# A change to a kernel

A Trainium2 kernel in Tile for eight cores. Each change is traced through the code before it is run; then its result is given, and at the end why.

## The reference

~~~python
import jax, jax.numpy as jnp
from jax import lax
import numpy as np
D_MODEL = 1024
BATCH = 1
SEQ = 1024
DEPTH = 1
N_META = 16
D_MIX = D_MODEL
HEAD_DIM = 64
D_ATTN = D_MIX // 2
N_ATTN_HEADS = D_ATTN // HEAD_DIM
D_CONV = D_MIX - D_ATTN
N_CONV_GROUPS = D_CONV // HEAD_DIM
CONV_WIDTH = 3
D_FF = 4 * D_MODEL
Q_BLOCK = 128
EPS = 1e-5
NEG_INF = -1e30
D_IN_PROJ = 3 * D_ATTN + N_ATTN_HEADS + 3 * D_CONV
kernel_name = "hymba_fox_shortconv_block"
def rms_norm(x, g):
    xf = x.astype(jnp.float32)
    y = xf * lax.rsqrt(jnp.mean(xf * xf, axis=-1, keepdims=True) + EPS)
    return (y * g.astype(jnp.float32)).astype(x.dtype)
def head_rms_norm(y, n_groups, g):
    b, l, c = y.shape
    yf = y.astype(jnp.float32).reshape(b, l, n_groups, c // n_groups)
    yf = yf * lax.rsqrt(jnp.mean(yf * yf, axis=-1, keepdims=True) + EPS)
    return (yf.reshape(b, l, c) * g.astype(jnp.float32)).astype(y.dtype)
def forgetting_attention(q, k, v, log_f):
    L = q.shape[1]
    cum = jnp.cumsum(log_f.astype(jnp.float32), axis=1).transpose(0, 2, 1)
    scale = HEAD_DIM ** -0.5
    n_blocks = (L - N_META) // Q_BLOCK
    bounds = [(0, N_META)] + [(N_META + i * Q_BLOCK, N_META + (i + 1) * Q_BLOCK)
                              for i in range(n_blocks)]
    outs = []
    for lo, hi in bounds:
        qb, kb, vb = q[:, lo:hi], k[:, :hi], v[:, :hi]
        s = jnp.einsum('bqhd,bkhd->bhqk', qb, kb,
                       preferred_element_type=jnp.float32) * scale
        decay = cum[:, :, lo:hi, None] - cum[:, :, None, :hi]
        causal = jnp.arange(hi)[None, :] <= jnp.arange(lo, hi)[:, None]
        s = jnp.where(causal, s + decay, NEG_INF)
        p = jax.nn.softmax(s, axis=-1)
        outs.append(jnp.einsum('bhqk,bkhd->bqhd', p.astype(vb.dtype), vb))
    return jnp.concatenate(outs, axis=1)
def causal_depthwise_conv(u, w):
    L = u.shape[1]
    up = jnp.pad(u, ((0, 0), (CONV_WIDTH - 1, 0), (0, 0)))
    y = w[0] * up[:, 0:L]
    for kk in range(1, CONV_WIDTH):
        y = y + w[kk] * up[:, kk:kk + L]
    return y
def setup_float32(seed: int = 0) -> dict:
    key = jax.random.key(0)
    ks = jax.random.split(key, 14)
    f32 = jnp.float32
    x = jax.random.normal(ks[0], (BATCH, SEQ, D_MODEL), f32)
    meta_tokens = jax.random.normal(ks[1], (N_META, D_MODEL), f32)
    norm_mix_g = 1.0 + 0.02 * jax.random.normal(ks[2], (DEPTH, D_MODEL), f32)
    w_in = jax.random.normal(ks[3], (DEPTH, D_MODEL, D_IN_PROJ), f32) * D_MODEL ** -0.5
    b_f = (jnp.linspace(1.0, 6.0, N_ATTN_HEADS, dtype=f32)[None, :]
           + 0.1 * jax.random.normal(ks[4], (DEPTH, N_ATTN_HEADS), f32))
    conv_w = jax.random.normal(ks[5], (DEPTH, CONV_WIDTH, D_CONV), f32) * CONV_WIDTH ** -0.5
    out_norm_g = 1.0 + 0.02 * jax.random.normal(ks[6], (DEPTH, D_MIX), f32)
    w_out = jax.random.normal(ks[7], (DEPTH, D_MIX, D_MODEL), f32) * D_MIX ** -0.5
    norm_mlp_g = 1.0 + 0.02 * jax.random.normal(ks[8], (DEPTH, D_MODEL), f32)
    w_ff1 = jax.random.normal(ks[9], (DEPTH, D_MODEL, D_FF), f32) * D_MODEL ** -0.5
    w_ff2 = jax.random.normal(ks[10], (DEPTH, D_FF, D_MODEL), f32) * D_FF ** -0.5
    final_norm_g = 1.0 + 0.02 * jax.random.normal(ks[11], (D_MODEL,), f32)
    return {"x": x, "meta_tokens": meta_tokens, "norm_mix_g": norm_mix_g, "w_in": w_in,
            "b_f": b_f, "conv_w": conv_w, "out_norm_g": out_norm_g, "w_out": w_out,
            "norm_mlp_g": norm_mlp_g, "w_ff1": w_ff1, "w_ff2": w_ff2,
            "final_norm_g": final_norm_g}
def reference_float32(x, meta_tokens, norm_mix_g, w_in, b_f, conv_w, out_norm_g, w_out,
              norm_mlp_g, w_ff1, w_ff2, final_norm_g):
    B = x.shape[0]
    meta = jnp.broadcast_to(meta_tokens.astype(x.dtype)[None], (B, N_META, D_MODEL))
    h = jnp.concatenate([meta, x], axis=1)
    L = h.shape[1]
    split_at = [D_ATTN, 2 * D_ATTN, 3 * D_ATTN, 3 * D_ATTN + N_ATTN_HEADS,
                3 * D_ATTN + N_ATTN_HEADS + D_CONV, 3 * D_ATTN + N_ATTN_HEADS + 2 * D_CONV]
    for layer in range(DEPTH):
        xn = rms_norm(h, norm_mix_g[layer])
        proj = jnp.einsum('bld,de->ble', xn, w_in[layer])
        q, k, v, f_logit, b_gate, c_gate, u = jnp.split(proj, split_at, axis=-1)
        log_f = jax.nn.log_sigmoid(f_logit.astype(jnp.float32) + b_f[layer].astype(jnp.float32))
        hs = (B, L, N_ATTN_HEADS, HEAD_DIM)
        y_attn = forgetting_attention(q.reshape(hs), k.reshape(hs), v.reshape(hs), log_f)
        y_attn = y_attn.reshape(B, L, D_ATTN)
        y_conv = b_gate * causal_depthwise_conv(c_gate * u, conv_w[layer].astype(u.dtype))
        y = jnp.concatenate([head_rms_norm(y_attn, N_ATTN_HEADS, out_norm_g[layer, :D_ATTN]),
                             head_rms_norm(y_conv, N_CONV_GROUPS, out_norm_g[layer, D_ATTN:])],
                            axis=-1)
        h = h + jnp.einsum('ble,ed->bld', y, w_out[layer])
        hn = rms_norm(h, norm_mlp_g[layer])
        a = jnp.square(jax.nn.relu(jnp.einsum('bld,df->blf', hn, w_ff1[layer])))
        h = h + jnp.einsum('blf,fd->bld', a, w_ff2[layer])
    h = rms_norm(h, final_norm_g)
    return h[:, N_META:]
_drawn_inputs = setup_float32
def setup_float32(seed=0):
    import zlib
    import numpy as np
    out = dict(_drawn_inputs(seed))
    spreads = {}
    factors = {'out_norm_g': 3.647, 'norm_mlp_g': 3.935, 'final_norm_g': 2.827}
    for name, (base, spread) in spreads.items():
        noise = np.random.default_rng([zlib.crc32(name.encode()), seed]).standard_normal(out[name].shape)
        drawn = base * np.exp(spread * noise) if base else spread * noise
        out[name] = __import__('jax').numpy.asarray(drawn.astype(out[name].dtype))
    for name, factor in factors.items():
        out[name] = (out[name] * factor).astype(out[name].dtype)
    return out
def setup_inputs():
    return {k: jnp.asarray(v).astype(jnp.bfloat16) for k, v in setup_float32(0).items()}
def reference(**inputs):
    out = reference_float32(**{k: v.astype(jnp.float32) for k, v in inputs.items()})
    return jax.tree.map(lambda v: v.astype(jnp.bfloat16), out)
~~~

## The kernel

This version passes the check below. Parts that the changes do not touch are left out, as marked.

~~~python
from contextlib import ExitStack
import concourse.bass as bass
from concourse import mybir
from concourse.libnrt import PhysicalAddress, get_dma_mask_from_physical, logical_to_physical_core_id
BF = mybir.dt.bfloat16
F32 = mybir.dt.float32
ALU = mybir.AluOpType
ACTF = mybir.ActivationFunctionType
AX = mybir.AxisListType
NC = 8
RG = [list(range(NC))]
D = 1024
L = 1040
NM = 16
S = 1024
EPS = 1e-5
NEG = -1e30
def input_shard_spec():
    return {}
def kernel(tc, ins, outs):
    nc = tc.nc
    x, meta = ins["x"], ins["meta_tokens"]
# ... lines 23 to 25 left out
    V, A, T, G, SY = nc.vector, nc.scalar, nc.tensor, nc.gpsimd, nc.sync
    pid = SY.partition_id()
    with (
        tc.manual_schedule(),
        tc.tile_pool(name="const", bufs=1) as cp,
        tc.tile_pool(name="psS", bufs=2, space=bass.MemoryType.PSUM) as pS,
        tc.tile_pool(name="psM", bufs=2, space=bass.MemoryType.PSUM) as pM,
        tc.tile_pool(name="psB", bufs=4, space=bass.MemoryType.PSUM) as pB,
        tc.tile_pool(name="wts", bufs=1) as wp,
        tc.tile_pool(name="mid", bufs=1) as mp,
    ):
        def pss(shape, dt=F32):
            return pS.tile(shape, dt, name="pss", tag="S")
        def psm(shape, dt=F32):
            return pM.tile(shape, dt, name="psm", tag="M")
        def psb(shape, dt=F32):
            return pB.tile(shape, dt, name="psb", tag="B")
        warm = cp.tile([128, 512], BF, name="warm")
        V.memset(warm[:], 1.0)
        epsf = cp.tile([128, 1], F32, name="epsf")
        V.memset(epsf[:], EPS)
        def rsq(o, i, scale, bias):
            A.activation(o, i, ACTF.Ln, scale=scale, bias=bias)
            A.activation(o, o, ACTF.Exp, scale=-0.5)
        A.preload_act_table_set("natural_log_exp_and_others")
        w1s = wp.tile([128, 8, 4096], BF, name="w1s")
        w2s = wp.tile([128, 16, 1024], BF, name="w2s")
        qT = mp.tile([128, S], BF, name="qT")
        kT = mp.tile([128, L], BF, name="kT")
        cS = mp.tile([128, L], BF, name="cS")
        cu = mp.tile([128, L], BF, name="cu")
        bS = mp.tile([128, S], BF, name="bS")
        vS = mp.tile([128, 9, 65], BF, name="vS")
        yT = [mp.tile([128, 512], BF, name=f"yT{h}") for h in range(2)]
        yall = [mp.tile([128, 8, 64], BF, name=f"yall{h}") for h in range(2)]
        xres = [mp.tile([128, 512], BF, name=f"xres{h}") for h in range(2)]
        hb = [mp.tile([128, 512], BF, name=f"hb{h}") for h in range(2)]
        h1 = [mp.tile([128, 512], F32, name=f"h1{h}") for h in range(2)]
        hnT = [mp.tile([128, 8, 64], BF, name=f"hnT{h}") for h in range(2)]
        gfin = mp.tile([128, 512], BF, name="gfin")
        gfinq = mp.tile([128, 256], BF, name="gfinq")
        aT = mp.tile([128, 32, 128], BF, name="aT")
        gmix = cp.tile([128, 8], BF, name="gmix")
        gmlp = cp.tile([128, 8], BF, name="gmlp")
        gout = cp.tile([128, 1], BF, name="gout")
        bfb = cp.tile([128, 8], BF, name="bfb")
        cw = cp.tile([128, 3], BF, name="cw")
        wf = cp.tile([128, 8, 8], BF, name="wf")
        with (
            tc.tile_pool(name="early", bufs=1) as ep,
            tc.tile_pool(name="work", bufs=2) as kp,
            ExitStack() as stack,
        ):
            xTc = [ep.tile([128, 8, 256], BF, name=f"xT{c}") for c in range(4)]
            win = ep.tile([128, 8, 3, 128], BF, name="win")
            x0 = ep.tile([128, D], BF, name="x0")
            xm = ep.tile([16, D], BF, name="xm")
            xo = ep.tile([128, 8, 128], BF, name="xo")
            xmT = ep.tile([128, 8, 16], BF, name="xmT")
            vT = ep.tile([64, L], BF, name="vT")
            xn = [ep.tile([128, D], BF, name=f"xn{m}") for m in range(2)]
            wo = ep.tile([128, 8, 1024], BF, name="wo")
            def after(d, prev):
                tc.add_manual_dep(d.ins, prev.ins.name,
                                  mybir.DependencyInfo(mybir.DependencyClass.Sync, mybir.DependencyReason.DATA),
                                  reason="pace")
            wi = w_in[0].rearrange("(k p) e -> p k e", p=128)
            A.dma_start(out=gmix[:], in_=ins["norm_mix_g"][0].rearrange("(k p) -> p k", p=128))
            A.dma_start(out=xm[:], in_=meta[:, :])
            A.dma_start(out=bfb[:], in_=ins["b_f"][0:1, :].partition_broadcast(128).rearrange("p a b -> p (a b)"))
            SY.dma_start(out=x0[:], in_=x[0, bass.ds(pid * 128, 128), :])
            SY.dma_start(out=wf[:], in_=wi[:, :, 1536:1544])
            def load_win(s, b):
                return SY.dma_start(out=win[:, :, s, 64 * b:64 * b + 64], in_=wi[:, :, bass.ds(pid * 64 + 512 * s + 1544 * b, 64)])
            for s, b in ((0, 0), (0, 1), (1, 0), (1, 1), (2, 0)):
                load_win(s, b)
            queue = []
            def weights(out, in_):
                d = SY.dma_start(out=out, in_=in_)
                if len(queue) >= 4:
                    after(d, queue[-4])
                queue.append(d)
                return d
            w1r = w1[0].rearrange("(k p) f -> p k f", p=128)
            w2r = w2[0].rearrange("(k p) f -> p k f", p=128)
            def later_loads(trigger):
                d = load_win(2, 1)
                after(d, trigger)
                d = SY.dma_start(out=cw[64:128, :], in_=ins["conv_w"][0, :, bass.ds(pid * 64, 64)].rearrange("a p -> p a"))
                og = ins["out_norm_g"][0].rearrange("(p a) -> p a", a=1)
                SY.dma_start(out=gout[0:64, :], in_=og[bass.ds(pid * 64, 64), :])
                SY.dma_start(out=gout[64:128, :], in_=og[bass.ds(pid * 64 + 512, 64), :])
                wo_r = w_out[0].rearrange("(h c p) n -> h p c n", h=2, p=64)
                for c in range(0, 8, 2):
                    for b in range(2):
                        weights(wo[64 * b:64 * b + 64, c:c + 2, :], wo_r[b][:, c:c + 2, :])
                SY.dma_start(out=gmlp[:], in_=ins["norm_mlp_g"][0].rearrange("(k p) -> p k", p=128))
                for b in range(2):
                    SY.dma_start(out=xres[0][64 * b:64 * b + 64, :], in_=x[0, bass.ds(pid * 64, 64), 512 * b:512 * b + 512])
                for q in range(4):
                    SY.dma_start(out=xres[1][32 * q:32 * q + 32, :].rearrange("t (u d) -> t u d", u=2),
                                 in_=x[0, bass.ds(pid * 64 + 512, 64), 256 * q:256 * q + 256].rearrange("(u t) d -> t u d", u=2))
                gf = ins["final_norm_g"].rearrange("(a d) -> a d", a=1)
                for b in range(2):
                    SY.dma_start(out=gfin[64 * b:64 * b + 64, :],
                                 in_=gf[:, 512 * b:512 * b + 512].partition_broadcast(64).rearrange("p a d -> p (a d)"))
                for q in range(4):
                    SY.dma_start(out=gfinq[32 * q:32 * q + 32, :],
                                 in_=gf[:, 256 * q:256 * q + 256].partition_broadcast(32).rearrange("p a d -> p (a d)"))
                for f0 in range(0, 4096, 512):
                    for k in range(0, 8, 2):
                        weights(w1s[:, k:k + 2, f0:f0 + 512], w1r[:, k:k + 2, f0:f0 + 512])
                for j in range(16):
                    weights(w2s[:, j:j + 1, :], w2r[:, j:j + 1, :])
            ident = cp.tile([128, 128], BF, name="ident")
            G.memset(ident[:], 0.0)
            G.affine_select(out=ident[:], in_=ident[:], compare_op=ALU.not_equal, fill=1.0,
                            base=0, pattern=[[-1, 128]], channel_multiplier=1)
            z = cp.tile([128, 2, 8], F32, name="z")
# ... lines 145 to 149 left out
            tri = cp.tile([128, 128], F32, name="tri")
# ... lines 151 to 153 left out
            onesf = cp.tile([128, 128], F32, name="onesf")
            G.memset(onesf[:], 1.0)
            gmixf = cp.tile([128, 8], F32, name="gmixf")
            V.tensor_copy(gmixf[:], gmix[:])
            bff = cp.tile([128, 8], F32, name="bff")
            V.tensor_copy(bff[:], bfb[:])
            pref = cp.tile([128, 9], F32, name="pref")
            V.memset(pref[:, 0:1], 0.0)
            zr = mp.tile([128, 8, 2], F32, name="zr")
            cc = stack.enter_context(tc.collective(
                replica_groups=RG, sems=7,
                shared_outs=[t[:] for t in xTc] + [zr[:], yall[0][:], yall[1][:]]))
            def warm_up(n):
                pw = psb([128, 512])
                for _ in range(n):
                    T.matmul(pw[:], lhsT=warm[:, 0:128], rhs=warm[:], start=True, stop=True)
            ss = [kp.tile([128, 2], F32, name=f"ss{m}") for m in range(2)]
            rs = [kp.tile([128, 1], F32, name=f"rs{m}") for m in range(2)]
            rows = [(x0, 128), (xm, 16)]
            def squares(m):
                src, n = rows[m]
                ja = kp.tile([128, 512], BF, name=f"ja{m}", tag="jk")
                jv = kp.tile([128, 512], BF, name=f"jv{m}", tag="jk")
                A.activation(ja[:n, :], src[:n, 0:512], ACTF.Square, accum_out=ss[m][:n, 0:1])
                V.scalar_tensor_tensor(jv[:n, :], src[:n, 512:1024], 1.0, src[:n, 512:1024],
                                       op0=ALU.mult, op1=ALU.mult, accum_out=ss[m][:n, 1:2])
            def inv_rms(m):
                src, n = rows[m]
                V.tensor_tensor(rs[m][:n, :], ss[m][:n, 0:1], ss[m][:n, 1:2], op=ALU.add)
                rsq(rs[m][:n, :], rs[m][:n, :], 1.0 / D, epsf[:n, :])
            warm_up(13)
            squares(1)
            squares(0)
            inv_rms(0)
            for h in range(2):
                V.tensor_scalar(xn[0][:, 512 * h:512 * h + 512], x0[:, 512 * h:512 * h + 512], rs[0][:, 0:1], None, op0=ALU.mult)
            triggers = []
            for h in range(2):
                tp = psm([128, 4, 128], BF)
                for k in range(4):
                    T.transpose(tp[:, k, :], xn[0][:, 512 * h + 128 * k:512 * h + 128 * k + 128], ident[:])
                V.tensor_tensor(xo[:, 4 * h:4 * h + 2, :], tp[:, 0:2, :],
                                gmixf[:, 4 * h:4 * h + 2].unsqueeze(2).broadcast_to([128, 2, 128]), op=ALU.mult)
                for k in range(2, 4):
                    A.activation(xo[:, 4 * h + k, :], tp[:, k, :], ACTF.Copy, scale=gmixf[:, 4 * h + k:4 * h + k + 1])
            for c in range(4):
                inc = cc.remote_dma_broadcast_einops(
                    xTc[c][:], xo[:, 2 * c:2 * c + 2, :].rearrange("p k t -> p (k t)"),
                    remote_sem=cc.sems[c], repeat="R p f -> S p R f")
                triggers.append(cc.last_trigger)
            warm_up(10)
            inv_rms(1)
            V.tensor_scalar(xn[1][:16, :], xm[:, :], rs[1][:16, 0:1], None, op0=ALU.mult)
            tpm = psm([128, 8, 16], BF)
            for k in range(8):
                T.transpose(tpm[:, k, :], xn[1][:16, 128 * k:128 * k + 128], ident[:16, :16])
            V.tensor_tensor(xmT[:], tpm[:], gmixf[:].unsqueeze(2).broadcast_to([128, 8, 16]), op=ALU.mult)
            later_loads(triggers[1])
            pf = psm([128, 2, 8])
            for k in range(8):
                T.matmul(pf[:, 0, :], lhsT=xo[:, k, :], rhs=wf[:, k, :], start=k == 0, stop=k == 7)
            warm_up(2)
            for k in range(8):
                T.matmul(pf[:16, 1, :], lhsT=xmT[:, k, :], rhs=wf[:, k, :], start=k == 0, stop=k == 7)
            V.tensor_tensor(z[:, 0, :], pf[:, 0, :], bff[:], op=ALU.add)
            V.tensor_tensor(z[:16, 1, :], pf[:16, 1, :], bff[:16, :], op=ALU.add)
            ab = cp.tile([128, 2, 8], F32, name="ab")
            A.activation(ab[:], z[:], ACTF.Abs)
            A.activation(ab[:], ab[:], ACTF.Exp, scale=-1.0)
            A.activation(ab[:], ab[:], ACTF.Ln, bias=1.0)
            V.tensor_scalar(z[:], z[:], -1.0, 0.0, op0=ALU.mult, op1=ALU.max)
            nl = cp.tile([128, 8, 2], F32, name="nl")
            V.tensor_tensor(nl[:].rearrange("p s t -> p t s"), z[:], ab[:], op=ALU.add)
            incz = cc.remote_dma_broadcast_einops(zr[:], nl[:].rearrange("p s t -> p (s t)"),
                                                  remote_sem=cc.sems[4], rearrange="R p (S t) -> S p R t")
            for c in range(4):
                cc.wait_inc(cc.sems[c], inc, acquire=[xTc[c][:]])
            cc.wait_inc(cc.sems[4], incz, acquire=[zr[:]])
            maskq = cp.tile([128, 128], BF, name="maskq")
            G.memset(maskq[:], 0.0)
            G.affine_select(out=maskq[:], in_=maskq[:], compare_op=ALU.is_ge, fill=NEG,
                            base=0, pattern=[[-1, 128]], channel_multiplier=1)
            maskk = cp.tile([128, 128], BF, name="maskk")
# ... lines 237 to 240 left out
            onesb = cp.tile([128, 64], BF, name="onesb")
            G.memset(onesb[:], 1.0)
            sqs = cp.tile([128, 1], F32, name="sqs")
            G.memset(sqs[:], 0.125)
            G.memset(sqs[64:65, :], EPS ** 0.5)
            nbias = cp.tile([128, 1], F32, name="nbias")
            G.memset(nbias[:], 0.0)
            G.memset(nbias[64:128, :], EPS)
            pairm = cp.tile([128, 128], F32, name="pairm")
# ... lines 250 to 253 left out
            quadm = cp.tile([128, 128], F32, name="quadm")
            G.memset(quadm[:], 0.0)
            for b in range(-96, 97, 32):
                G.affine_select(out=quadm[:], in_=quadm[:], compare_op=ALU.not_equal, fill=1.0,
                                base=b, pattern=[[-1, 128]], channel_multiplier=1)
            cwf = cp.tile([128, 3], F32, name="cwf")
            G.tensor_copy(cwf[64:128, :], cw[64:128, :])
            goutf = cp.tile([128, 1], F32, name="goutf")
            G.tensor_copy(goutf[:], gout[:])
            gmlpf = cp.tile([128, 8], F32, name="gmlpf")
            G.tensor_copy(gmlpf[:], gmlp[:])
            acc = [[psb([128, 512]) for h in range(2)] for s in range(2)] + [[pss([128, 512]) for h in range(2)]]
            def proj(c, s, h):
                for k in range(2):
                    T.matmul(acc[s][h][:].rearrange("p (r t) -> p r t", r=4), lhsT=win[:, 2 * c + k, s, :],
                             rhs=xTc[c][:, 4 * h:4 * h + 4, 128 * k:128 * k + 128],
                             start=c + k == 0, stop=c == 3 and k == 1)
            def proj_qk(c):
                for s in range(2):
                    for h in range(2):
                        proj(c, s, h)
            proj_qk(0)
            def proj_meta(ss):
                pmt = psm([128, 3, 16])
                for s in ss:
                    for k in range(8):
                        T.matmul(pmt[:, s, :], lhsT=win[:, k, s, :], rhs=xmT[:, k, :], start=k == 0, stop=k == 7)
                return pmt
            pmt = proj_meta([1])
            A.activation(kT[0:64, 0:16], pmt[0:64, 1, :], ACTF.Copy)
            V.tensor_copy(cS[64:128, 0:16], pmt[64:128, 1, :])
            proj_qk(1)
            proj_qk(2)
            nlf = cp.tile([128, 9], F32, name="nlf")
            V.tensor_copy(nlf[:, 0:1], zr[:, 0, 1:2])
            V.tensor_copy(nlf[:, 1:9], zr[:, :, 0])
            V.tensor_tensor_scan(pref[:, 1:9], onesf[:, 0:8], nlf[:, 0:8], 0.0, op0=ALU.mult, op1=ALU.add)
            pc = psm([128, 9])
            T.matmul(pc[:], lhsT=tri[:], rhs=nlf[:], start=True, stop=False)
            T.matmul(pc[:], lhsT=onesf[:], rhs=pref[:], start=False, stop=True)
            cum = cp.tile([128, 9], F32, name="cum")
            V.tensor_copy(cum[:], pc[:])
            csp = cp.tile([128, 9, 3], BF, name="csp")
# ... lines 297 to 318 left out
            nmx = cp.tile([128, 8, 3], F32, name="nmx")
            msp = cp.tile([128, 8], BF, name="msp")
            def neg_max(o, i):
                V.tensor_reduce(o, i, axis=AX.X, op=ALU.max, negate=True)
            def meta_max(h):
                pmm = psm([128, 4, 16])
                for i in range(4):
                    q0 = 512 * h + 128 * i
                    T.matmul(pmm[:, i, :], lhsT=qT[:, q0:q0 + 128], rhs=kT[:, 0:16], start=True, stop=True)
                neg_max(nmx[:, 4 * h:4 * h + 4, 1], pmm[:])
            def row_max(i):
                q = qT[:, 128 * i:128 * i + 128]
                nk = 128 * (i + 1)
                for lo in range(0, nk, 512):
                    ps = psm([128, 512]) if i < 4 else psb([128, 512])
                    n = min(512, nk - lo)
                    diag = lo + n == nk
                    T.matmul(ps[:, :n], lhsT=q, rhs=kT[:, 16 + lo:16 + lo + n], start=True, stop=not diag)
                    if diag:
                        T.matmul(ps[:, n - 128:n], lhsT=ident[:], rhs=maskq[:], start=False, stop=True)
                    neg_max(nmx[:, i, 0:1] if lo == 0 else nmx[:, i, 2:3], ps[:, :n])
            def max_join(h):
                V.tensor_reduce(msp[:, 4 * h:4 * h + 4], nmx[:, 4 * h:4 * h + 4, 0:2 + h], axis=AX.X, op=ALU.min)
            def max_rows(h):
                pt = psm([128, 512])
                for i in range(4):
                    T.matmul(pt[96:97, 128 * i:128 * i + 128], lhsT=msp[:, 4 * h + i:4 * h + i + 1], rhs=ident[:], start=True, stop=True)
                A.activation(qT[96:97, 512 * h:512 * h + 512], pt[96:97, :], ACTF.Copy)
            def v_tokens(h):
                pv = psm([128, 5, 64], BF)
                if h == 0:
                    T.transpose(pv[0:16, 0, :], vT[0:64, 0:16], ident[0:64, 0:64])
                for j in range(4):
                    c0 = 16 + 512 * h + 128 * j
                    T.transpose(pv[:, 1 + j, :], vT[0:64, c0:c0 + 128], ident[0:64, 0:64])
                if h == 0:
                    V.tensor_copy(vS[0:16, 0, 0:64], pv[0:16, 0, :])
                V.tensor_copy(vS[:, 1 + 4 * h:5 + 4 * h, 0:64], pv[:, 1:5, :])
            cs = slice(64, 128)
            t1 = [kp.tile([128, 512], BF, name=f"t1c{h}", bufs=1) for h in range(2)]
            t1g = [kp.tile([128, 512], F32, name=f"t1g{h}", bufs=1) for h in range(2)]
            t2c = [kp.tile([128, 512], BF, name=f"t2c{h}", bufs=1) for h in range(2)]
            def conv_vec(h, part):
                lo, t = 512 * h, t1[h][cs, :]
                if part == 0:
                    V.tensor_scalar(t, cu[cs, lo + 14:lo + 526], cwf[cs, 0:1], None, op0=ALU.mult)
                    V.scalar_tensor_tensor(t, cu[cs, lo + 15:lo + 527], cwf[cs, 1:2], t, op0=ALU.mult, op1=ALU.add)
                else:
                    V.scalar_tensor_tensor(t, cu[cs, lo + 16:lo + 528], cwf[cs, 2:3], t, op0=ALU.mult, op1=ALU.add)
                    V.tensor_tensor(t, t, bS[cs, lo:lo + 512], op=ALU.mult)
            def conv_sq(h):
                A.activation(t2c[h][cs, :], t1[h][cs, :], ACTF.Square, scale=0.125)
                G.tensor_scalar(t1g[h][cs, :], t1[h][cs, :], goutf[cs, 0:1], None, op0=ALU.mult)
            class Attend:
                def __init__(self, h):
                    self.h, self.q, self.n, self.p = h, 512 * h, 4 * h + 5, {}
                def geo(self, j):
                    if j == 0:
                        return 16, self.q, 0
                    return 128, max(self.q, 128 * (j - 1)), 16 + 128 * (j - 1)
                def s(self, j):
                    nk, q0, k0 = self.geo(j)
                    n = self.q + 512 - q0
                    diag = j > 4 * self.h
                    ps = psb([128, 512])
                    T.matmul(ps[:nk, :n], lhsT=kT[:, k0:k0 + nk], rhs=qT[:, q0:q0 + n], start=True, stop=not diag)
                    if diag:
                        T.matmul(ps[:, 0:128], lhsT=ident[:], rhs=maskk[:], start=False, stop=True)
                    p = kp.tile([128, 512], BF, name="p", bufs=3)
                    A.activation(p[:nk, :n], ps[:nk, :n], ACTF.Exp)
                    self.p[j] = p
                def pv(self, j):
                    if j == 0:
                        self.o = pss([65, 512])
                    nk, q0, _ = self.geo(j)
                    T.matmul(self.o[:, q0 - self.q:], lhsT=vS[:nk, j, :], rhs=self.p[j][:nk, :self.q + 512 - q0],
                             start=j == 0, stop=j == self.n - 1)
                def sq(self):
                    self.t2 = kp.tile([128, 512], BF, name="t2", tag="jk")
                    A.activation(self.t2[0:65, :], self.o[:], ACTF.Square, scale=sqs[0:65, 0:1])
                def norm_mm(self):
                    h = self.h
                    self.pn = pn = psm([128, 512])
                    T.matmul(pn[cs, :], lhsT=onesb[cs, :], rhs=t2c[h][cs, :], start=True, stop=True)
                    T.matmul(pn[0:64, :], lhsT=onesb[0:65, :], rhs=self.t2[0:65, :], start=True, stop=True)
                def norm(self):
                    h = self.h
                    rr = kp.tile([128, 512], F32, name="rr")
                    rsq(rr[:], self.pn[:], 1.0, nbias[:])
                    G.tensor_tensor(yT[h][cs, :], t1g[h][cs, :], rr[cs, :], op=ALU.mult)
                    V.scalar_tensor_tensor(yT[h][0:64, :], self.o[0:64, :], goutf[0:64, 0:1], rr[0:64, :], op0=ALU.mult, op1=ALU.mult)
            def share(h):
                inc = cc.remote_dma_broadcast_einops(yall[h][:], yT[h][:], remote_sem=cc.sems[5 + h],
                                                     rearrange="R p (S t) -> S p R t")
                cc.wait_inc(cc.sems[5 + h], inc, acquire=[yall[h][:]])
            rms = {}
            class OutProj:
                def __init__(self, h):
                    self.h = h
# ... lines 418 to 434 left out
                def turn(self):
# ... lines 436 to 442 left out
                    for i in range(2):
                        for s in (2 * i, 2 * i + 1):
                            T.transpose(tp[:, s, :], hb[self.h][:, 128 * s:128 * s + 128], ident[:])
                        if self.h == 0:
                            V.tensor_tensor(hv[:, 2 * i:2 * i + 2], tp[:, 2 * i:2 * i + 2, :].rearrange("p s (b t) -> p s b t", b=2),
                                            gv[:, 2 * i:2 * i + 2].unsqueeze(3).broadcast_to([128, 2, 2, 64]), op=ALU.mult)
                        else:
                            V.tensor_tensor(hv[:, i], tp[:, 2 * i:2 * i + 2, :].rearrange("p s (q t) -> p s q t", q=4),
                                            gv.unsqueeze(3).broadcast_to([128, 2, 4, 32]), op=ALU.mult)
                def sq(self):
                    h = self.h
                    V.tensor_tensor(h1[h][:], self.o[:], xres[h][:], op=ALU.add)
                    hj = kp.tile([128, 512], BF, name="hj", tag="jk")
                    self.s1 = kp.tile([128, 2], F32, name="s1")
                    for u in range(2):
                        c = slice(256 * u, 256 * u + 256)
                        A.activation(hj[:, c], h1[h][:, c], ACTF.Square, accum_out=self.s1[:, u:u + 1])
                def scale(self):
                    h = self.h
                    pp = psm([128, 2])
                    if h == 0:
                        for u in range(2):
                            T.matmul(pp[:, 0:1], lhsT=pairm[:], rhs=self.s1[:, u:u + 1], start=u == 0, stop=u == 1)
                    else:
                        T.matmul(pp[:], lhsT=quadm[:], rhs=self.s1[:], start=True, stop=True)
                    r = rms[h] = mp.tile([128, 2], F32, name=f"r1{h}")
                    A.activation(r[:, 0:1 + h], pp[:, 0:1 + h], ACTF.Ln, scale=1.0 / D, bias=epsf[:])
                    A.activation(r[:, 0:1 + h], r[:, 0:1 + h], ACTF.Exp, scale=-1.0)
            class Ff1:
                def __init__(self, h):
                    self.h = h
                def mm(self, g, fs=range(8)):
                    if 0 in fs:
                        self.p = pss([128, 8, 64])
                    for f in fs:
                        for k in range(8):
                            f0 = 1024 * g + 128 * f
                            T.matmul(self.p[:, f, :], lhsT=w1s[:, k, f0:f0 + 128], rhs=hnT[self.h][:, k, :], start=k == 0, stop=k == 7)
                    if 7 in fs:
                        r = kp.tile([128, 8, 64], F32, name="r", tag="rr")
                        A.activation(r[:], self.p[:], ACTF.Relu)
                        V.tensor_tensor(aT[:, 8 * g:8 * g + 8, 64 * self.h:64 * self.h + 64], self.p[:], r[:], op=ALU.mult)
            def evac_k(h):
                V.tensor_copy(kT[0:64, 16 + 512 * h:528 + 512 * h], acc[1][h][0:64, :])
# ... lines 487 to 596 left out
        with tc.tile_pool(name="late", bufs=1, reuse_waits="tile") as lp, tc.tile_pool(name="lwork", bufs=2) as kp:
            w2b = lp.tile([128, 16, 1024], BF, name="w2b")
# ... lines 599 to 601 left out
            every = [lp.tile([128, 8, n], BF, name=f"every{i}") for i, n in enumerate(width)]
            for i in range(3):
                G.memset(every[i][:], 0.0)
            def w2f(f):
                return w2s[:, f, :] if f < 16 else w2b[:, f - 16, :]
            f2 = [psb([128, n]) for n in width]
            def ff2(i, f):
                if i == 0:
                    for b in range(2):
                        T.matmul(f2[0][64 * b:64 * b + 64, :], lhsT=aT[:, f, 0:64],
                                 rhs=w2f(f)[:, 512 * b:512 * b + 512], start=f == 0, stop=f == 31)
                else:
                    t0 = 32 + 32 * i
                    for q in range(4):
                        T.matmul(f2[i][32 * q:32 * q + 32, :], lhsT=aT[:, f, t0:t0 + 32],
                                 rhs=w2f(f)[:, 256 * q:256 * q + 256], start=f == 0, stop=f == 31, tile_position=(0, 32 * q))
            with tc.collective(replica_groups=RG, sems=3, shared_outs=[e[:] for e in every]) as cc:
                s2, h2, fins = {}, {}, {}
                def squares2(i):
                    n = width[i]
                    h2[i] = kp.tile([128, n], F32, name=f"h2{i}")
                    s2[i] = kp.tile([128, 2], F32, name="s2")
                    hj = kp.tile([128, n], BF, name=f"hj2{i}")
                    hs = h1[0] if i == 0 else h1[1][:, 256 * (i - 1):256 * i]
                    rm = rms[0][:, 0:1] if i == 0 else rms[1][:, i - 1:i]
                    for j in range(2):
                        c = slice(n // 2 * j, n // 2 * (j + 1))
                        V.scalar_tensor_tensor(h2[i][:, c], f2[i][:, c], rm, hs[:, c], op0=ALU.mult, op1=ALU.add)
                        A.activation(hj[:, c], h2[i][:, c], ACTF.Square, accum_out=s2[i][:, j:j + 1])
                def finish(i):
                    pp = psm([128, 1])
                    for j in range(2):
                        T.matmul(pp[:], lhsT=quadm[:] if i else pairm[:], rhs=s2[i][:, j:j + 1], start=j == 0, stop=j == 1)
                    r2 = kp.tile([128, 1], F32, name="r2")
                    rsq(r2[:], pp[:], 1.0 / D, epsf[:])
                    fins[i] = kp.tile([128, width[i]], BF, name=f"fin{i}")
                    V.scalar_tensor_tensor(fins[i][:], h2[i][:], r2[:, 0:1], gfinq[:] if i else gfin[:], op0=ALU.mult, op1=ALU.mult)
                def gather(i):
                    for arm in tc.SwitchCoreId([mybir.EngineType.Pool], n=512):
                        rank, first = arm.logical % NC, arm.logical - arm.logical % NC
                        phys = [logical_to_physical_core_id(first + r, arm.node_id_4, trn_type="TRN2") for r in range(NC)]
                        to = PhysicalAddress.from_phys(phys[0])
                        if rank == 0 and i == 0:
                            cc.wait_entry_barrier(synchronizes=[e[:] for e in every])
                        total = sum(get_dma_mask_from_physical(p, phys[0]).bit_count() for p in phys)
                        cc.remote_dma(every[i][:, rank, :], fins[i][:], remote_sem=cc.sems[i], pid=to.pnc,
                                      routing_id=to.rid, dma_engine_mask=get_dma_mask_from_physical(phys[rank], phys[0]))
                        if rank == 0:
                            cc.wait_inc(cc.sems[i], total, acquire=[every[i][:]])
                def store(i):
                    if i == 0:
                        for b in range(2):
                            o = out[0, 0:512, 512 * b:512 * b + 512]
                            SY.dma_start(out=o.rearrange("(r t) d -> t r d", t=64), in_=every[0][64 * b:64 * b + 64, :, :])
                    else:
                        for q in range(4):
                            o = out[0, 512:1024, 256 * q:256 * q + 256].rearrange("(r u t) d -> u t r d", u=2, t=32)[i - 1]
                            (A if q % 2 else SY).dma_start(out=o, in_=every[i][32 * q:32 * q + 32, :, :])
                for j in range(24):
                    ff2(0, j)
                for j in range(24):
                    ff2(1, j)
                for j in range(24, 32):
                    ff2(0, j)
                squares2(0)
                for j in range(24, 32):
                    ff2(1, j)
                finish(0)
                squares2(1)
                for j in range(16):
                    ff2(2, j)
                finish(1)
                for j in range(16, 32):
                    ff2(2, j)
                squares2(2)
                finish(2)
# ... lines 678 to 681 left out
~~~

## The check

Each version is built for the chip and then run in the instruction-level simulator with its race detector on. The run must end, and the outputs must be finite and agree with the reference within bounds. A version can fail by a data race, a semaphore race, a deadlock, NaN or inf, wrong values, a read of memory that it has not written, or a refusal by the build. The simulator fills memory that was never written with NaN and refuses most reads of bytes that still belong to an earlier tile. Tile gives a tile its slot at its first write; tiles of one tag take their slots in the order in which the code first writes them, while other ready work may be reordered; a deadlock over slots is found when the kernel is built.

## Change 1, to the kernel above

~~~diff
--- before.py
+++ after.py
@@ -76,7 +76,8 @@
             tc.tile_pool(name="work", bufs=2) as kp,
             ExitStack() as stack,
         ):
-            xTc = [ep.tile([128, 8, 256], BF, name=f"xT{c}") for c in range(4)]
+            chunk = ((0, 1), (1, 3), (3, 5), (5, 8))
+            xTc = [ep.tile([128, 8, 128 * (b - a)], BF, name=f"xT{c}") for c, (a, b) in enumerate(chunk)]
             win = ep.tile([128, 8, 3, 128], BF, name="win")
             x0 = ep.tile([128, D], BF, name="x0")
             xm = ep.tile([16, D], BF, name="xm")
@@ -93,7 +94,8 @@
             A.dma_start(out=gmix[:], in_=ins["norm_mix_g"][0].rearrange("(k p) -> p k", p=128))
             A.dma_start(out=xm[:], in_=meta[:, :])
             A.dma_start(out=bfb[:], in_=ins["b_f"][0:1, :].partition_broadcast(128).rearrange("p a b -> p (a b)"))
-            SY.dma_start(out=x0[:], in_=x[0, bass.ds(pid * 128, 128), :])
+            for h in range(2):
+                SY.dma_start(out=x0[:, 512 * h:512 * h + 512], in_=x[0, bass.ds(pid * 128, 128), 512 * h:512 * h + 512])
             SY.dma_start(out=wf[:], in_=wi[:, :, 1536:1544])
             def load_win(s, b):
                 return SY.dma_start(out=win[:, :, s, 64 * b:64 * b + 64], in_=wi[:, :, bass.ds(pid * 64 + 512 * s + 1544 * b, 64)])
@@ -115,26 +117,29 @@
                 og = ins["out_norm_g"][0].rearrange("(p a) -> p a", a=1)
                 SY.dma_start(out=gout[0:64, :], in_=og[bass.ds(pid * 64, 64), :])
                 SY.dma_start(out=gout[64:128, :], in_=og[bass.ds(pid * 64 + 512, 64), :])
+                gf = ins["final_norm_g"].rearrange("(a d) -> a d", a=1)
+                small = [(gmlp[:], ins["norm_mlp_g"][0].rearrange("(k p) -> p k", p=128))]
+                for b in range(2):
+                    small.append((xres[0][64 * b:64 * b + 64, :], x[0, bass.ds(pid * 64, 64), 512 * b:512 * b + 512]))
+                for q in range(4):
+                    small.append((xres[1][32 * q:32 * q + 32, :].rearrange("t (u d) -> t u d", u=2),
+                                  x[0, bass.ds(pid * 64 + 512, 64), 256 * q:256 * q + 256].rearrange("(u t) d -> t u d", u=2)))
+                for b in range(2):
+                    small.append((gfin[64 * b:64 * b + 64, :],
+                                  gf[:, 512 * b:512 * b + 512].partition_broadcast(64).rearrange("p a d -> p (a d)")))
+                for q in range(4):
+                    small.append((gfinq[32 * q:32 * q + 32, :],
+                                  gf[:, 256 * q:256 * q + 256].partition_broadcast(32).rearrange("p a d -> p (a d)")))
                 wo_r = w_out[0].rearrange("(h c p) n -> h p c n", h=2, p=64)
                 for c in range(0, 8, 2):
                     for b in range(2):
                         weights(wo[64 * b:64 * b + 64, c:c + 2, :], wo_r[b][:, c:c + 2, :])
-                SY.dma_start(out=gmlp[:], in_=ins["norm_mlp_g"][0].rearrange("(k p) -> p k", p=128))
-                for b in range(2):
-                    SY.dma_start(out=xres[0][64 * b:64 * b + 64, :], in_=x[0, bass.ds(pid * 64, 64), 512 * b:512 * b + 512])
-                for q in range(4):
-                    SY.dma_start(out=xres[1][32 * q:32 * q + 32, :].rearrange("t (u d) -> t u d", u=2),
-                                 in_=x[0, bass.ds(pid * 64 + 512, 64), 256 * q:256 * q + 256].rearrange("(u t) d -> t u d", u=2))
-                gf = ins["final_norm_g"].rearrange("(a d) -> a d", a=1)
-                for b in range(2):
-                    SY.dma_start(out=gfin[64 * b:64 * b + 64, :],
-                                 in_=gf[:, 512 * b:512 * b + 512].partition_broadcast(64).rearrange("p a d -> p (a d)"))
-                for q in range(4):
-                    SY.dma_start(out=gfinq[32 * q:32 * q + 32, :],
-                                 in_=gf[:, 256 * q:256 * q + 256].partition_broadcast(32).rearrange("p a d -> p (a d)"))
                 for f0 in range(0, 4096, 512):
                     for k in range(0, 8, 2):
                         weights(w1s[:, k:k + 2, f0:f0 + 512], w1r[:, k:k + 2, f0:f0 + 512])
+                        if small:
+                            o, i = small.pop(0)
+                            SY.dma_start(out=o, in_=i)
                 for j in range(16):
                     weights(w2s[:, j:j + 1, :], w2r[:, j:j + 1, :])
             ident = cp.tile([128, 128], BF, name="ident")
@@ -167,41 +172,54 @@
                 pw = psb([128, 512])
                 for _ in range(n):
                     T.matmul(pw[:], lhsT=warm[:, 0:128], rhs=warm[:], start=True, stop=True)
-            ss = [kp.tile([128, 2], F32, name=f"ss{m}") for m in range(2)]
+            ss = [kp.tile([128, 4], F32, name=f"ss{m}") for m in range(2)]
             rs = [kp.tile([128, 1], F32, name=f"rs{m}") for m in range(2)]
             rows = [(x0, 128), (xm, 16)]
             def squares(m):
                 src, n = rows[m]
-                ja = kp.tile([128, 512], BF, name=f"ja{m}", tag="jk")
-                jv = kp.tile([128, 512], BF, name=f"jv{m}", tag="jk")
-                A.activation(ja[:n, :], src[:n, 0:512], ACTF.Square, accum_out=ss[m][:n, 0:1])
-                V.scalar_tensor_tensor(jv[:n, :], src[:n, 512:1024], 1.0, src[:n, 512:1024],
-                                       op0=ALU.mult, op1=ALU.mult, accum_out=ss[m][:n, 1:2])
+                for h in range(2):
+                    ja = kp.tile([128, 256], BF, name=f"ja{m}{h}", tag="jk")
+                    jv = kp.tile([128, 256], BF, name=f"jv{m}{h}", tag="jk")
+                    a, b = src[:n, 512 * h:512 * h + 256], src[:n, 512 * h + 256:512 * h + 512]
+                    A.activation(ja[:n, :], a, ACTF.Square, accum_out=ss[m][:n, 2 * h:2 * h + 1])
+                    V.scalar_tensor_tensor(jv[:n, :], b, 1.0, b, op0=ALU.mult, op1=ALU.mult,
+                                           accum_out=ss[m][:n, 2 * h + 1:2 * h + 2])
             def inv_rms(m):
                 src, n = rows[m]
-                V.tensor_tensor(rs[m][:n, :], ss[m][:n, 0:1], ss[m][:n, 1:2], op=ALU.add)
+                V.tensor_reduce(rs[m][:n, :], ss[m][:n, :], axis=AX.X, op=ALU.add)
                 rsq(rs[m][:n, :], rs[m][:n, :], 1.0 / D, epsf[:n, :])
-            warm_up(13)
+            def scaled(a, b):
+                V.tensor_scalar(xn[0][:, a:b], x0[:, a:b], rs[0][:, 0:1], None, op0=ALU.mult)
+            tps = {}
+            def turned(k):
+                if k % 4 == 0:
+                    tps[k // 4] = psm([128, 4, 128], BF)
+                T.transpose(tps[k // 4][:, k % 4, :], xn[0][:, 128 * k:128 * k + 128], ident[:])
+            def gained(k):
+                if k in (1, 4, 7):
+                    A.activation(xo[:, k, :], tps[k // 4][:, k % 4, :], ACTF.Copy, scale=gmixf[:, k:k + 1])
+                else:
+                    V.tensor_scalar(xo[:, k, :], tps[k // 4][:, k % 4, :], gmixf[:, k:k + 1], None, op0=ALU.mult)
+            warm_up(12)
             squares(1)
             squares(0)
             inv_rms(0)
-            for h in range(2):
-                V.tensor_scalar(xn[0][:, 512 * h:512 * h + 512], x0[:, 512 * h:512 * h + 512], rs[0][:, 0:1], None, op0=ALU.mult)
-            triggers = []
-            for h in range(2):
-                tp = psm([128, 4, 128], BF)
-                for k in range(4):
-                    T.transpose(tp[:, k, :], xn[0][:, 512 * h + 128 * k:512 * h + 128 * k + 128], ident[:])
-                V.tensor_tensor(xo[:, 4 * h:4 * h + 2, :], tp[:, 0:2, :],
-                                gmixf[:, 4 * h:4 * h + 2].unsqueeze(2).broadcast_to([128, 2, 128]), op=ALU.mult)
-                for k in range(2, 4):
-                    A.activation(xo[:, 4 * h + k, :], tp[:, k, :], ACTF.Copy, scale=gmixf[:, 4 * h + k:4 * h + k + 1])
-            for c in range(4):
-                inc = cc.remote_dma_broadcast_einops(
-                    xTc[c][:], xo[:, 2 * c:2 * c + 2, :].rearrange("p k t -> p (k t)"),
-                    remote_sem=cc.sems[c], repeat="R p f -> S p R f")
+            scaled(0, 128)
+            scaled(128, 512)
+            for k in range(8):
+                turned(k)
+            gained(0)
+            gained(1)
+            scaled(512, 1024)
+            for k in range(2, 8):
+                gained(k)
+            triggers, incs = [], []
+            for c, (a, b) in enumerate(chunk):
+                incs.append(cc.remote_dma_broadcast_einops(
+                    xTc[c][:], xo[:, a:b, :].rearrange("p k t -> p (k t)"),
+                    remote_sem=cc.sems[c], repeat="R p f -> S p R f"))
                 triggers.append(cc.last_trigger)
-            warm_up(10)
+            warm_up(8)
             inv_rms(1)
             V.tensor_scalar(xn[1][:16, :], xm[:, :], rs[1][:16, 0:1], None, op0=ALU.mult)
             tpm = psm([128, 8, 16], BF)
@@ -212,7 +230,20 @@
             pf = psm([128, 2, 8])
             for k in range(8):
                 T.matmul(pf[:, 0, :], lhsT=xo[:, k, :], rhs=wf[:, k, :], start=k == 0, stop=k == 7)
-            warm_up(2)
+            acc = [[psb([128, 512]) for h in range(2)] for s in range(2)] + [[pss([128, 512]) for h in range(2)]]
+            def proj(c, s, h):
+                a, b = chunk[c]
+                for k in range(a, b):
+                    T.matmul(acc[s][h][:].rearrange("p (r t) -> p r t", r=4), lhsT=win[:, k, s, :],
+                             rhs=xTc[c][:, 4 * h:4 * h + 4, 128 * (k - a):128 * (k - a) + 128],
+                             start=k == 0, stop=k == 7)
+            def proj_qk(c):
+                for s in range(2):
+                    for h in range(2):
+                        proj(c, s, h)
+            for c in range(4):
+                cc.wait_inc(cc.sems[c], incs[c], acquire=[xTc[c][:]])
+            proj_qk(0)
             for k in range(8):
                 T.matmul(pf[:16, 1, :], lhsT=xmT[:, k, :], rhs=wf[:, k, :], start=k == 0, stop=k == 7)
             V.tensor_tensor(z[:, 0, :], pf[:, 0, :], bff[:], op=ALU.add)
@@ -226,8 +257,6 @@
             V.tensor_tensor(nl[:].rearrange("p s t -> p t s"), z[:], ab[:], op=ALU.add)
             incz = cc.remote_dma_broadcast_einops(zr[:], nl[:].rearrange("p s t -> p (s t)"),
                                                   remote_sem=cc.sems[4], rearrange="R p (S t) -> S p R t")
-            for c in range(4):
-                cc.wait_inc(cc.sems[c], inc, acquire=[xTc[c][:]])
             cc.wait_inc(cc.sems[4], incz, acquire=[zr[:]])
             maskq = cp.tile([128, 128], BF, name="maskq")
             G.memset(maskq[:], 0.0)
@@ -262,17 +291,7 @@
             G.tensor_copy(goutf[:], gout[:])
             gmlpf = cp.tile([128, 8], F32, name="gmlpf")
             G.tensor_copy(gmlpf[:], gmlp[:])
-            acc = [[psb([128, 512]) for h in range(2)] for s in range(2)] + [[pss([128, 512]) for h in range(2)]]
-            def proj(c, s, h):
-                for k in range(2):
-                    T.matmul(acc[s][h][:].rearrange("p (r t) -> p r t", r=4), lhsT=win[:, 2 * c + k, s, :],
-                             rhs=xTc[c][:, 4 * h:4 * h + 4, 128 * k:128 * k + 128],
-                             start=c + k == 0, stop=c == 3 and k == 1)
-            def proj_qk(c):
-                for s in range(2):
-                    for h in range(2):
-                        proj(c, s, h)
-            proj_qk(0)
+            proj_qk(1)
             def proj_meta(ss):
                 pmt = psm([128, 3, 16])
                 for s in ss:
@@ -282,7 +301,6 @@
             pmt = proj_meta([1])
             A.activation(kT[0:64, 0:16], pmt[0:64, 1, :], ACTF.Copy)
             V.tensor_copy(cS[64:128, 0:16], pmt[64:128, 1, :])
-            proj_qk(1)
             proj_qk(2)
             nlf = cp.tile([128, 9], F32, name="nlf")
             V.tensor_copy(nlf[:, 0:1], zr[:, 0, 1:2])
@@ -454,15 +472,14 @@
                     V.tensor_tensor(h1[h][:], self.o[:], xres[h][:], op=ALU.add)
                     hj = kp.tile([128, 512], BF, name="hj", tag="jk")
                     self.s1 = kp.tile([128, 2], F32, name="s1")
-                    for u in range(2):
-                        c = slice(256 * u, 256 * u + 256)
+                    for u in range(1 + h):
+                        c = slice(256 * u, 256 * u + 512 // (1 + h))
                         A.activation(hj[:, c], h1[h][:, c], ACTF.Square, accum_out=self.s1[:, u:u + 1])
                 def scale(self):
                     h = self.h
                     pp = psm([128, 2])
                     if h == 0:
-                        for u in range(2):
-                            T.matmul(pp[:, 0:1], lhsT=pairm[:], rhs=self.s1[:, u:u + 1], start=u == 0, stop=u == 1)
+                        T.matmul(pp[:, 0:1], lhsT=pairm[:], rhs=self.s1[:, 0:1], start=True, stop=True)
                     else:
                         T.matmul(pp[:], lhsT=quadm[:], rhs=self.s1[:], start=True, stop=True)
                     r = rms[h] = mp.tile([128, 2], F32, name=f"r1{h}")
@@ -620,18 +637,15 @@
                 def squares2(i):
                     n = width[i]
                     h2[i] = kp.tile([128, n], F32, name=f"h2{i}")
-                    s2[i] = kp.tile([128, 2], F32, name="s2")
+                    s2[i] = kp.tile([128, 1], F32, name="s2")
                     hj = kp.tile([128, n], BF, name=f"hj2{i}")
-                    hs = h1[0] if i == 0 else h1[1][:, 256 * (i - 1):256 * i]
+                    hs = h1[0][:] if i == 0 else h1[1][:, 256 * (i - 1):256 * i]
                     rm = rms[0][:, 0:1] if i == 0 else rms[1][:, i - 1:i]
-                    for j in range(2):
-                        c = slice(n // 2 * j, n // 2 * (j + 1))
-                        V.scalar_tensor_tensor(h2[i][:, c], f2[i][:, c], rm, hs[:, c], op0=ALU.mult, op1=ALU.add)
-                        A.activation(hj[:, c], h2[i][:, c], ACTF.Square, accum_out=s2[i][:, j:j + 1])
+                    V.scalar_tensor_tensor(h2[i][:], f2[i][:], rm, hs, op0=ALU.mult, op1=ALU.add)
+                    A.activation(hj[:], h2[i][:], ACTF.Square, accum_out=s2[i][:])
                 def finish(i):
                     pp = psm([128, 1])
-                    for j in range(2):
-                        T.matmul(pp[:], lhsT=quadm[:] if i else pairm[:], rhs=s2[i][:, j:j + 1], start=j == 0, stop=j == 1)
+                    T.matmul(pp[:], lhsT=quadm[:] if i else pairm[:], rhs=s2[i][:], start=True, stop=True)
                     r2 = kp.tile([128, 1], F32, name="r2")
                     rsq(r2[:], pp[:], 1.0 / D, epsf[:])
                     fins[i] = kp.tile([128, width[i]], BF, name=f"fin{i}")
@@ -657,16 +671,14 @@
                         for q in range(4):
                             o = out[0, 512:1024, 256 * q:256 * q + 256].rearrange("(r u t) d -> u t r d", u=2, t=32)[i - 1]
                             (A if q % 2 else SY).dma_start(out=o, in_=every[i][32 * q:32 * q + 32, :, :])
-                for j in range(24):
-                    ff2(0, j)
-                for j in range(24):
-                    ff2(1, j)
-                for j in range(24, 32):
+                for j in range(32):
                     ff2(0, j)
                 squares2(0)
-                for j in range(24, 32):
+                for j in range(16):
                     ff2(1, j)
                 finish(0)
+                for j in range(16, 32):
+                    ff2(1, j)
                 squares2(1)
                 for j in range(16):
                     ff2(2, j)
~~~

### Trace

1. Hunks in order, no judgement.
- `chunk` and `xTc`: four tiles of widths 128, 256, 256 and 384 instead of 4 × 256.
- `x0` arrives by two DMAs, columns 0–511 and 512–1023.
- `later_loads`: gmlp, xres, gfin and gfinq loads move into `small`, popped between w1 loads.
- `squares`/`inv_rms`: `ss` is [128, 4], `jk` tiles are 256 wide, and a `tensor_reduce` makes the sum.
- `scaled`, `turned`, `gained`: the `xn[0]` scaling, eight transposes into `tps[0]`, `tps[1]` (tag M), and writes of `xo[:, k, :]`.
- Broadcasts use `chunk` and a list `incs`; `warm_up` counts change to 12 and 8, and the 2 is removed.
- `acc`/`proj`/`proj_qk(0)` and the chunk waits move before the meta half of `pf`; `proj_qk(1)` moves up.
- OutProj `sq`/`scale`: one accumulator column for h=0.
- Tail: one square per piece, `s2` [128, 1], and a new ff2 order.

2. Chunk shapes. Widths sum to 1+2+2+3 = 8 blocks, so 8 × 8 × 128 elements in total, as with 4 × 256; no growth. Chunk 3 sends `xo[:, 5:8, :]`, f = 384, into `xTc[3]` [128, 8, 384]. `proj` with c=3, k=7 reads columns 128·(7−5) = 256 to 383, within 384. The accumulation starts at `k == 0` (c=0) and stops at `k == 7` (c=3). Indices agree.

3. `x0` in halves: writers cover 0–511 and 512–1023. `squares(0)` for h=0 reads 0–255 and 256–511; for h=1 it reads 512–767 and 768–1023. Every read follows its DMA in the code, so Tile makes a wait. Closed.

4. `small` holds 1+2+4+2+4 = 13 entries and the w1 loop runs 8 × 4 = 32 times, so all 13 are issued. gmlp's reader `G.tensor_copy(gmlpf[:], gmlp[:])` stands after `later_loads(triggers[1])`. The paced queue counts only `weights`. Closed.

5. Statistics. `ss[m]` columns: h=0 writes 0 and 1, h=1 writes 2 and 3, and the reduce reads all four over `:n`. Output `rs` is fp32. The `jk` tag has 2 slots; the order ja10, jv10, ja11, jv11, ja00 and so on alternates, and none of these tiles is read later. No slot cycle.

6. Now the new front, in program order:
`scaled(0, 128)`, `scaled(128, 512)`, then `for k in range(8): turned(k)`, then `gained(0)`, `gained(1)`, then `scaled(512, 1024)`.
`scaled(a, b)` writes `xn[0][:, a:b]`. After two calls, columns 0–511 are written.
- k=0: allocates `tps[0]`, transposes columns 0–127. Written by the first call.
- k=3: columns 384–511. Written by the second call.
- k=4: allocates `tps[1]`, transposes `xn[0][:, 512:640]`.
- k=7: `xn[0][:, 896:1024]`.

Who writes columns 512–1023 before k=4? The only writer of `xn[0]` is `scaled`, and its third call stands after the whole transpose loop. The before-version scaled both halves (`for h in range(2): V.tensor_scalar(xn[0][:, 512 * h:...`) ahead of any transpose; those lines are removed.

7. Can the scheduler repair this? Tile tracks dependencies by the order in which accesses are traced. The transpose of k=4 is traced first and the write later, so the pair is a write-after-read: `scaled(512, 1024)` waits for the transposes, not the reverse. `tc.manual_schedule()` is in force as well. Reordering of ready work may not cross that edge. So on every schedule the four transposes read columns 512–1023 unwritten.

8. What lies in those bytes? `xn[0]` is an `early` tile with bufs=1, and it has its slot from `scaled(0, 128)`. The printed tiles of `wts`, `mid` and `const` were opened outside and stay live, and no earlier pool is printed as closed. The bytes are therefore never written, and the simulator holds NaN there. The transposes are pass-through matmuls, so `tps[1]` carries that; `gained(4..7)` reads it for `xo[:, 4:8, :]`, which chunks 2 and 3 are to send to all cores. The logits `pf` read `xo` for every k, so everything downstream depends on it. Is it merely a scaling mistake with finite values? No: the bytes have had no writer at all.

9. Slots on tag M: `tps[0]` and `tps[1]` take the two slots; `tpm` waits for `gained(0..3)`, which read `tps[0]`. `scaled(512, 1024)` waits on transposes that wait on the slot, `ident` and the first scaled halves, and on T stand behind `warm_up(12)`. No cycle precedes the read.

10. `gained`: VectorE reads bf16 PSUM with a [128, 1] fp32 pointer scalar and writes bf16 to SBUF; the Trainium skill (PSUM page) permits PSUM reads of any dtype on VectorE and ScalarE. Engines k=1, 4, 7 on A and the rest on V share a bank, and Tile serializes same-bank pairs. Closed.

11. `acc` on tag B: the three warm-up uses are now two, slots 0 and 1; the four acc tiles take the four slots in turn as the warm-ups retire. `proj_qk(0)` waits on `cc.sems[0]`; each core's chunk 0 sends its own `xo[:, 0, :]`. The pool waits for chunks now stand before `incz`, but all four chunk sends are issued before them. No cross-core cycle.
`pf`'s second group opens with `start` on the same bank after the first group ended; `first_mm` clears bits and not data, so the first column keeps its values.

12. OutProj h=0: slice 0–511, one accumulator, and `scale` reads only `s1[:, 0:1]`. The unwritten column 1 is not read. h=1: slices 0–255 and 256–511 as before.

13. Tail: `f2[1]` runs j = 0–15 then 16–31, start at 0, stop at 31; `f2[0]` completes before `squares2(0)`. `s2` single column is written and read whole. Closed.

14. Weighing. Shapes, slots, semaphores and the tail close. One fault stands: `turned(4)` to `turned(7)` read `xn[0][:, 512:1024]` ahead of their only writer `scaled(512, 1024)`, certain on every schedule and met early. NaN on the way is the consequence; the read of never-written memory comes first. The forecast is a failure by that read, with NaN as the nearest other label.

Verdict before the run: it reads memory that it has not written, or goes out of bounds (chance of passing: 3 in 100).

### Result

The version produced NaN or inf.

~~~text
concourse.bass_interp.WorkerFailure: Worker process crashed during simulation: 1 (exit code 1), 2 (exit code 1), 3 (exit code 1), 4 (exit code 1), 5 (exit code 1), 6 (exit code 1), 7 (exit code 1), 8 (exit code 1)
Worker 1 raised bass_rust.NonfiniteError: psm_249 has 16384 nan elements, 100%
(The other workers' errors are in this exception's `raised`, and on stderr.)
~~~

## Trying a fix

Steps 6 to 8 found this fault. `psm_249` fits `tps[1]`: its 16384 NaN elements are the 128 × 128 output of `turned(4)`. A repair must trace `scaled(512, 1024)` before `turned(4)`; splitting the transpose loop does so and keeps the early first half.

~~~diff
--- before.py
+++ after.py
@@ -207,9 +207,11 @@
             scaled(0, 128)
             scaled(128, 512)
-            for k in range(8):
+            for k in range(4):
                 turned(k)
             gained(0)
             gained(1)
             scaled(512, 1024)
+            for k in range(4, 8):
+                turned(k)
             for k in range(2, 8):
                 gained(k)
~~~

`turned(4)` to `turned(7)` now follow the only writer of columns 512 to 1023, so Tile makes them wait for it. `scaled(512, 1024)` waits for `inv_rms(0)` alone. `tps[1]` takes the second slot of tag M, still before `tpm`, and `gained(4)` to `gained(7)` stay behind their transposes. No tile or byte is added. The main risk is a later fault hidden by the early NaN, in the moved projections or the tail; steps 11 to 13 found none. Chance of passing: 92 in 100.

The patched version passed the check.

The run confirms that the reordering removes the NaN and that no fault hidden behind it fails this check; it was not on a chip. The patch cures the fault and gives up no part of the change. Moving `scaled(512, 1024)` ahead of the whole transpose loop would also do. The forecast's "waits for `inv_rms(0)` alone" is false: it also reads `x0`, and on V it is issued behind `gained(0)`.

## Why change 1 failed

Reads follow the order of the lines: Tile takes a read traced before a write as one that the write must wait for, so no schedule can put the later write first. Before the change, a loop scaled both halves of `xn[0]` ahead of every transpose, which protected these reads.

On a chip (not run) there is harm: the transposes would take whatever stale bytes lie there, the scaled values of columns 512 to 1023 would never reach `xo[:, 4:8, :]`, and chunks 2 and 3 would spread the error to all cores.

The trace in hindsight. The forecast was right about the cause; step 6 decided it, and steps 7 and 8 followed it to NaN. Step 14 is false in "the read of never-written memory comes first": no read of never-written memory was refused, and the message reports NaN in a PSUM tile.

Step 11 is false in "The pool waits for chunks": `cc.wait_inc` by default executes nothing and holds no engine; later uses of `xTc[c]` wait for the count. Its finding of no cycle stands, and the patched version, which keeps those lines, passed.

The remaining counts recompute: widths 1+2+2+3 = 8, 13 small loads against 32 loads of `w1s`, two printed warm-ups. The lines that steps 10 to 13 closed also stand in the patched version. It gives the slots of step 9 in the same order, and that step's finding of no cycle holds there too.

To carry over. When a producer is split into column ranges and interleaved with a loop that consumes them, list for each trip which columns it reads and check that the call writing them stands earlier in the code.
